# Reworked start-up: input transpose banks, first weight loads, vector-table DMAs and the opening products

A Trainium2 kernel in raw Bass, reviewed for correctness before it was run.

## The reference

~~~python
import jax, jax.numpy as jnp
from jax import lax
import numpy as np
D_MODEL = 1024
BATCH = 1
SEQ = 256
DEPTH = 1
N_HEADS = 8
HEAD_DIM = 64
ATTN_WIDTH = N_HEADS * HEAD_DIM
CONV_WIDTH = D_MODEL // 2
CONV_KERNEL = 31
MOBA_BLOCK = 256
MOBA_TOPK = 3
Q_CHUNK = 64
D_FF = 4 * D_MODEL
EPS = 1e-6
IN_COLS = 3 * ATTN_WIDTH + 2 * CONV_WIDTH + 2 * D_MODEL
kernel_name = "hybrid_moba_conformer_conv_block"
def rmsnorm(x, g):
    xf = x.astype(jnp.float32)
    y = xf * lax.rsqrt(jnp.mean(xf * xf, axis=-1, keepdims=True) + EPS)
    return (y * g.astype(jnp.float32)).astype(x.dtype)
def layernorm(x, g, b):
    xf = x.astype(jnp.float32)
    mu = jnp.mean(xf, axis=-1, keepdims=True)
    var = jnp.mean(jnp.square(xf - mu), axis=-1, keepdims=True)
    y = (xf - mu) * lax.rsqrt(var + EPS)
    return (y * g.astype(jnp.float32) + b.astype(jnp.float32)).astype(x.dtype)
def gather_blocks(blocks, idx):
    return jax.vmap(jax.vmap(lambda bl, ix: bl[ix]))(blocks, idx)
def moba_attention(q, k, v):
    b, h, s, dh = q.shape
    nb = -(-s // MOBA_BLOCK)
    s_pad = nb * MOBA_BLOCK
    pad = [(0, 0), (0, 0), (0, s_pad - s), (0, 0)]
    kb = jnp.pad(k, pad).reshape(b, h, nb, MOBA_BLOCK, dh)
    vb = jnp.pad(v, pad).reshape(b, h, nb, MOBA_BLOCK, dh)
    scale = dh ** -0.5
    k_mean = jnp.mean(kb.astype(jnp.float32), axis=3)
    gate = jnp.einsum('bhsd,bhnd->bhsn', q.astype(jnp.float32), k_mean)
    q_blk = jnp.arange(s) // MOBA_BLOCK
    past = jnp.arange(nb)[None, :] < q_blk[:, None]
    gate = jnp.where(past, gate, -jnp.inf)
    k_sel = max(1, min(MOBA_TOPK, nb - 1))
    top_val, top_idx = lax.top_k(gate, k_sel)
    sel_valid = jnp.isfinite(top_val)
    pos_in_block = jnp.arange(MOBA_BLOCK)
    n_chunks = s // Q_CHUNK
    def chunk(i):
        s0 = i * Q_CHUNK
        qc = lax.dynamic_slice_in_dim(q, s0, Q_CHUNK, axis=2)
        idx = lax.dynamic_slice_in_dim(top_idx, s0, Q_CHUNK, axis=2)
        ok = lax.dynamic_slice_in_dim(sel_valid, s0, Q_CHUNK, axis=2)
        k_g = gather_blocks(kb, idx)
        v_g = gather_blocks(vb, idx)
        own = s0 // MOBA_BLOCK
        k_own = lax.dynamic_index_in_dim(kb, own, axis=2, keepdims=False)
        v_own = lax.dynamic_index_in_dim(vb, own, axis=2, keepdims=False)
        l_sel = jnp.einsum('bhcd,bhckld->bhckl', qc, k_g).astype(jnp.float32) * scale
        l_sel = jnp.where(ok[..., None], l_sel, -jnp.inf)
        l_own = jnp.einsum('bhcd,bhld->bhcl', qc, k_own).astype(jnp.float32) * scale
        qpos = s0 + jnp.arange(Q_CHUNK)
        causal = (own * MOBA_BLOCK + pos_in_block)[None, :] <= qpos[:, None]
        l_own = jnp.where(causal, l_own, -jnp.inf)
        logits = jnp.concatenate([l_sel.reshape(b, h, Q_CHUNK, k_sel * MOBA_BLOCK), l_own], axis=-1)
        p = jax.nn.softmax(logits, axis=-1)
        p_sel = p[..., :k_sel * MOBA_BLOCK].reshape(b, h, Q_CHUNK, k_sel, MOBA_BLOCK)
        p_own = p[..., k_sel * MOBA_BLOCK:]
        o = (jnp.einsum('bhckl,bhckld->bhcd', p_sel, v_g.astype(jnp.float32))
             + jnp.einsum('bhcl,bhld->bhcd', p_own, v_own.astype(jnp.float32)))
        return o.astype(q.dtype)
    out = lax.map(chunk, jnp.arange(n_chunks))
    return out.transpose(1, 2, 0, 3, 4).reshape(b, h, s, dh)
def conformer_conv(u, w_dw, b_dw, ln_g, ln_b):
    a, g = jnp.split(u, 2, axis=-1)
    z = a * jax.nn.sigmoid(g)
    z = lax.conv_general_dilated(
        z, w_dw[:, None, :].astype(z.dtype), window_strides=(1,),
        padding=[(CONV_KERNEL - 1, 0)],
        dimension_numbers=('NWC', 'WIO', 'NWC'),
        feature_group_count=CONV_WIDTH) + b_dw
    z = layernorm(z, ln_g, ln_b)
    return jax.nn.silu(z)
def setup_inputs(seed: int = 0) -> dict:
    key = jax.random.key(seed)
    ks = jax.random.split(key, 20)
    n = jax.random.normal
    f = jnp.float32
    return {
        "x": n(ks[0], (BATCH, SEQ, D_MODEL), f),
        "g_mix": 1.0 + 0.02 * n(ks[1], (DEPTH, D_MODEL), f),
        "w_in": n(ks[2], (DEPTH, D_MODEL, IN_COLS), f) * D_MODEL ** -0.5,
        "b_glu": 0.02 * n(ks[3], (DEPTH, 2 * CONV_WIDTH), f),
        "w_dw": n(ks[4], (DEPTH, CONV_KERNEL, CONV_WIDTH), f) * CONV_KERNEL ** -0.5,
        "b_dw": 0.02 * n(ks[5], (DEPTH, CONV_WIDTH), f),
        "ln_g": 1.0 + 0.02 * n(ks[6], (DEPTH, CONV_WIDTH), f),
        "ln_b": 0.02 * n(ks[7], (DEPTH, CONV_WIDTH), f),
        "w_conv_pw": n(ks[8], (DEPTH, CONV_WIDTH, D_MODEL), f) * CONV_WIDTH ** -0.5,
        "b_conv_pw": 0.02 * n(ks[9], (DEPTH, D_MODEL), f),
        "w_attn_up": n(ks[10], (DEPTH, ATTN_WIDTH, D_MODEL), f) * ATTN_WIDTH ** -0.5,
        "w_out": n(ks[11], (DEPTH, D_MODEL, D_MODEL), f) * D_MODEL ** -0.5,
        "g_ffn": 1.0 + 0.02 * n(ks[12], (DEPTH, D_MODEL), f),
        "w_ff1": n(ks[13], (DEPTH, D_MODEL, D_FF), f) * D_MODEL ** -0.5,
        "w_ff2": n(ks[14], (DEPTH, D_FF, D_MODEL), f) * D_FF ** -0.5,
        "g_final": 1.0 + 0.02 * n(ks[15], (D_MODEL,), f),
    }
def reference(x, g_mix, w_in, b_glu, w_dw, b_dw, ln_g, ln_b, w_conv_pw, b_conv_pw,
              w_attn_up, w_out, g_ffn, w_ff1, w_ff2, g_final):
    b, s, _ = x.shape
    c_q = ATTN_WIDTH
    c_k = 2 * ATTN_WIDTH
    c_v = 3 * ATTN_WIDTH
    c_u = c_v + 2 * CONV_WIDTH
    c_ga = c_u + D_MODEL
    for l in range(DEPTH):
        h = rmsnorm(x, g_mix[l])
        proj = h @ w_in[l]
        q = proj[..., :c_q].reshape(b, s, N_HEADS, HEAD_DIM).transpose(0, 2, 1, 3)
        k = proj[..., c_q:c_k].reshape(b, s, N_HEADS, HEAD_DIM).transpose(0, 2, 1, 3)
        v = proj[..., c_k:c_v].reshape(b, s, N_HEADS, HEAD_DIM).transpose(0, 2, 1, 3)
        u = proj[..., c_v:c_u] + b_glu[l]
        gate_a = jax.nn.sigmoid(proj[..., c_u:c_ga])
        gate_c = jax.nn.sigmoid(proj[..., c_ga:])
        o = moba_attention(q, k, v).transpose(0, 2, 1, 3).reshape(b, s, ATTN_WIDTH)
        branch_a = o @ w_attn_up[l]
        cz = conformer_conv(u, w_dw[l], b_dw[l], ln_g[l], ln_b[l])
        branch_c = cz @ w_conv_pw[l] + b_conv_pw[l]
        merged = gate_a * branch_a + gate_c * branch_c
        x = x + merged @ w_out[l]
        h = rmsnorm(x, g_ffn[l])
        x = x + jnp.square(jax.nn.relu(h @ w_ff1[l])) @ w_ff2[l]
    return rmsnorm(x, g_final)
_drawn_inputs = setup_inputs
def setup_inputs(seed=0):
    import zlib
    import numpy as np
    out = dict(_drawn_inputs(seed))
    spreads = {}
    factors = {'g_mix': 6.01,
     'b_glu': 8.0,
     'b_dw': 12.966,
     'ln_g': 26.14,
     'ln_b': 26.5,
     'b_conv_pw': 18.977,
     'g_ffn': 8.832,
     'g_final': 8.102}
    for name, (base, spread) in spreads.items():
        noise = np.random.default_rng([zlib.crc32(name.encode()), seed]).standard_normal(out[name].shape)
        drawn = base * np.exp(spread * noise) if base else spread * noise
        out[name] = __import__('jax').numpy.asarray(drawn.astype(out[name].dtype))
    for name, factor in factors.items():
        out[name] = (out[name] * factor).astype(out[name].dtype)
    return out
~~~

## The kernel before

This version passed the check below.

Parts that the change does not touch are left out, as marked.

~~~python
from contextlib import ExitStack
import concourse.bass as bass
from concourse import mybir
P = 128
T = 256
TT = T // P
D = 1024
KD = D // P
HEADS, HD = 8, 64
A = HEADS * HD
C = D // 2
CC = C // P
TAPS = 31
F = 4 * D
W = 512
HK = 4
EPS = 1e-6
SCALE = HD ** -0.5
MASKED = -1e30
SLOTS = 4
WARM = 9
WARM_AGAIN = 5
AHEAD = 3
AHEAD_LOOP = 2
ORDER = [3, 4, 0, 1, 2, 5, 6, 7, 8]
UG, Q, K, V, GA, GC = 1, 2, 3, 4, 5, 7
U_ATTN = 2 * len(ORDER)
U_CONV = U_ATTN + 2
U_OUT = U_CONV + 2
U_FF = U_OUT + 4
FB = F // W
U_LOOP = U_FF + 2
U_LAST = U_LOOP + 4 * (FB - 1)
UNITS = U_LAST + 2
assert U_LOOP % SLOTS == 0
S_VEC = 1
GLU_AT = {2: 0, 4: 1}
S_QT, S_KT = 6, 8
S_ATT = 9
PAIRS = HEADS // 2
S_OLO = S_ATT + 6
S_GATE = 14
S_LN = 16
S_SILU = U_ATTN
CONV = [(tap, c) for tap in range(1, 10) for c in (0, 1)]
CONV += [(tap, c) for tap in range(1, 10) for c in (2, 3)]
CONV += [(tap, c) for tap in range(10, TAPS) for c in range(4)]
CONV_AT = {2: 6, 3: 12, 4: 9, 5: 9, 6: 9, 7: 9, 8: 9, 9: 6, 10: 8, 11: 8, 12: 8, 13: 12, 14: 10, 15: 5}
assert len(CONV) == sum(CONV_AT.values()) == (TAPS - 1) * 4
F32 = mybir.dt.float32
F32R = mybir.dt.float32r
BF16 = mybir.dt.bfloat16
ALU = mybir.AluOpType
ACT = mybir.ActivationFunctionType
AX = mybir.AxisListType
V_BGLU, V_BDW, V_LNG, V_LNB, V_GFFN = 0, 8, 12, 16, 20
VROWS = 28
def conv_share(step):
    first = sum(CONV_AT[m] for m in CONV_AT if m < step)
    return range(first, first + CONV_AT.get(step, 0))
def conv_before(m):
    tap, c = CONV[m]
    return CONV.index((tap - 1, c)) if tap > 1 else None
def build(nc, x, g_mix, w_in, b_glu, w_dw, b_dw, ln_g, ln_b, w_conv_pw, b_conv_pw,
          w_attn_up, w_out, g_ffn, w_ff1, w_ff2, g_final, out):
    x_v = x.rearrange("b (t p) d -> p (b t) d", p=P)
    out_v = out.rearrange("b (t p) d -> p (b t) d", p=P)
    win_v = w_in.rearrange("l (c p) n -> p (l c) n", p=P)
    wattn_v = w_attn_up.rearrange("l (c p) n -> p (l c) n", p=P)
    wconv_v = w_conv_pw.rearrange("l (c p) n -> p (l c) n", p=P)
    wout_v = w_out.rearrange("l (c p) n -> p (l c) n", p=P)
    wff1_v = w_ff1.rearrange("l (c p) n -> p (l c) n", p=P)
    wff2_v = w_ff2.rearrange("l (f c p) n -> (l f) p c n", p=P, c=HK)
    def unit_source(n):
        if n < U_ATTN:
            b, half = divmod(n, 2)
            rows = win_v[:, HK * half:HK * half + HK]
            return rows[:, :, ORDER[b] * W:ORDER[b] * W + W]
        if n < U_OUT:
            v = wattn_v if n < U_CONV else wconv_v
            col = (n - U_ATTN) % 2
            return v[:, :, col * W:col * W + W]
# ... lines 83 to 90 left out
    with ExitStack() as ctx:
        def sb(name, shape, dt=F32):
            return ctx.enter_context(nc.sbuf_tensor(name, shape, dt))
        def sem(name):
            return ctx.enter_context(nc.semaphore(name))
        raw = sb("raw", [P, SLOTS, HK, W])
        w_hi = sb("w_hi", [P, SLOTS, HK, W], F32R)
        w_lo = sb("w_lo", [P, SLOTS, HK, W], F32R)
        a_hi = sb("a_hi", [P, KD, T], F32R)
        a_lo = sb("a_lo", [P, KD, T], F32R)
        b_both = sb("b_both", [P, KD, 2, T], F32R)
        b_hi, b_lo = b_both[:, :, 0], b_both[:, :, 1]
# ... lines 103 to 105 left out
        v_nat = sb("v_nat", [P, TT, A])
        qk_t = sb("qk_t", [P, 2, CC, T])
        probs = sb("probs", [P, 768])
        probs_t = sb("probs_t", [P, 768])
        o_t = sb("o_t", [P, CC, T])
        PAD = TAPS - 1
        z = sb("z", [P, CC, PAD + T])
        conv = sb("conv", [P, CC, T])
        zn = sb("zn", [P, TT, C])
        gmix = sb("gmix", [P, KD])
        vec = sb("vec", [P, VROWS])
        dw = sb("dw", [P, TAPS * CC])
        gfin_bc = sb("gfin_bc", [P, D])
        ident = sb("ident", [P, P])
# ... lines 120 to 129 left out
        ln_var = sb("ln_var", [P, TT])
        smax = sb("smax", [P, PAIRS, 4])
        nbias = sb("nbias", [P, PAIRS, 4])
        psums = sb("psums", [P, PAIRS, 4])
        rinv = sb("rinv", [P, PAIRS, 4])
        gmix_rows = o_t[0:KD, 2, 0:P]
        vec_rows = o_t[0:VROWS, 0, 0:P]
        dw_rows = o_t[0:TAPS * CC, 1, 0:P]
        bias_bc = gfin_bc
        hid = nat[:, 0, :].rearrange("p (c t) -> p c t", c=4)
        hid_sq = nat[:, 1, :].rearrange("p (c t) -> p c t", c=4)
        silu_x = zn[:, :, :].rearrange("p t c -> p (t c)").rearrange("p (c t) -> p c t", c=CC)
        ps = ctx.enter_context(nc.psum_tensor("ps", [P, 8, W], F32))
        TB, SB0 = 4, 6
        def x_chunk(k):
            bank = (4, 5, 2, 3)[k // 2]
            return ps[:, bank, k % 2 * T:k % 2 * T + T]
        def tile_chunks(bank, t):
            return ps[:, bank + t, :].rearrange("p (c t) -> p c t", c=4)
        def o_pair():
            return ps[:, TB + 1, T:2 * T]
        def chunks(bank):
            return ps[:, bank:bank + 2, :].rearrange("p b n -> p (b n)").rearrange("p (c t) -> p c t", c=4)
        raw_full = [sem(f"raw_full{i}") for i in range(SLOTS)]
        x_full = [sem(f"x_full{t}") for t in range(TT)]
        first_full = sem("first_full")
        first_hi = [sem(f"first_hi{k}") for k in range(2)]
        first_lo = sem("first_lo")
        second_full = sem("second_full")
        second_hi = sem("second_hi")
        second_lo = sem("second_lo")
        third_full = sem("third_full")
        third_hi = sem("third_hi")
        third_lo = sem("third_lo")
        fourth_full = sem("fourth_full")
        fourth_hi = sem("fourth_hi")
        fourth_lo = sem("fourth_lo")
        gmix_full = sem("gmix_full")
        gmix_tr = sem("gmix_tr")
        gmix_made = sem("gmix_made")
        zero_made = sem("zero_made")
        tile_done = sem("tile_done")
        vec_full = sem("vec_full")
        bc_full = sem("bc_full")
        hi_made = sem("hi_made")
        lo_made = sem("lo_made")
        used = sem("used")
        const_made = sem("const_made")
# ... lines 178 to 180 left out
        x_tr = sem("x_tr")
        xt_hi = sem("xt_hi")
        xt_lo = sem("xt_lo")
        sq_made = sem("sq_made")
# ... lines 185 to 244 left out
        block = ctx.enter_context(nc.Block())
        def raw_count(n):
            return 16 * (n // SLOTS + 2)
        @block.sync
        def _(sp):
            def load(n, source):
                if n >= SLOTS:
                    sp.wait_ge(lo_made, n - SLOTS + 1)
                sp.dma_start(raw[:, n % SLOTS], source).then_inc(raw_full[n % SLOTS], 16)
            def load_halves(n, rows, full):
                for part in range(2):
                    sp.dma_start(raw[:, n, rows, part * W // 2:(part + 1) * W // 2],
                                 glu_source(n, part)[:, rows]).then_inc(full, 16)
            for t in range(TT):
                sp.dma_start(res[:, t], x_v[:, t]).then_inc(x_full[t], 16)
            load_halves(0, slice(0, 2), first_full)
            load_halves(0, slice(2, HK), raw_full[0])
            load_halves(1, slice(0, 2), second_full)
            load_halves(1, slice(2, HK), raw_full[1])
            load_halves(2, slice(0, 2), third_full)
            load_halves(2, slice(2, HK), raw_full[2])
            load_halves(3, slice(0, 2), fourth_full)
            load_halves(3, slice(2, HK), raw_full[3])
            for n in range(4, U_LOOP):
                load(n, unit_source(n))
                if n == 8:
                    sp.dma_start(bias_bc[:], b_conv_pw.to_broadcast([P, D])).then_inc(bias_full, 16)
                if n == U_LOOP - 1:
                    sp.wait_ge(bias_set, 2 * TT)
                    sp.dma_start(gfin_bc[:], g_final.rearrange("(a d) -> a d", a=1).to_broadcast([P, D])).then_inc(bc_full, 16)
            with sp.Fori(0, FB - 1) as i:
                for j in range(4):
                    if j < 2:
                        source = wff1_v[:, HK * j:HK * j + HK, bass.ds(i * W + W, W)]
                    else:
                        source = wff2_v[bass.ds(i, 1), :, :, (j - 2) * W:(j - 1) * W].rearrange("f p c n -> p (f c) n")
                    sp.wait_ge(lo_made, i * 4 + (U_LOOP + j - SLOTS + 1))
                    sp.dma_start(raw[:, j], source).then_inc(raw_full[j], 16)
            for j in range(2):
                load(U_LAST + j, wff2_v[FB - 1, :, :, j * W:j * W + W])
            for t in range(TT):
                sp.wait_ge(out_made, t + 1)
                sp.dma_start(out_v[:, t, 0:W], res[:, t, 0:W]).then_inc(stored, 16)
            sp.wait_ge(stored, 32 * TT)
        @block.gpsimd
        def _(pool):
# ... lines 291 to 302 left out
            def inverse_root(k, source, count):
                pool.wait_ge(ms_made, count)
                n = source.shape[1]
                nc.gpsimd.tensor_tensor(rstd[:, k, 0:n], source, half_neg[:, 0:n], ALU.pow).then_inc(rstd_made, 1)
            inverse_root(0, ms[:, 0], 1)
            inverse_root(1, ln_var[:], 2)
            for t in range(TT):
                inverse_root(3 + t, ms[:, 2, t:t + 1], 4 + t)
        @block.scalar
        def _(act):
            act.dma_start(gmix_rows, g_mix.rearrange("l (c p) -> (l c) p", p=P)).then_inc(gmix_full, 16)
            def high(n):
                act.wait_ge(raw_full[n % SLOTS], raw_count(n))
                if n >= SLOTS:
                    act.wait_ge(used, n - SLOTS + 1)
                part = slice(0, HK) if n > 3 else slice(2, HK)
                nc.scalar.copy(w_hi[:, n % SLOTS, part], raw[:, n % SLOTS, part]).then_inc(hi_made, 1)
            act.wait_ge(zero_made, 1)
            nc.scalar.activation(first_sig[:], zero_b[:, 0:1], ACT.Sigmoid)
            for row, v in ((V_BGLU, b_glu), (V_BDW, b_dw), (V_LNG, ln_g), (V_LNB, ln_b), (V_GFFN, g_ffn)):
                rows = v.shape[1] // P
                act.dma_start(o_t[row:row + rows, 0, 0:P], v.rearrange("l (c p) -> (l c) p", p=P)).then_inc(vec_full, 16)
            act.dma_start(dw_rows, w_dw.rearrange("l j (c p) -> (l j c) p", p=P)).then_inc(vec_full, 16)
            def square_input(t):
                nc.scalar.activation(nat[:, t], res[:, t], ACT.Square, accum_out=sq_sum[:, 0, t:t + 1]).then_inc(sq_made, 1)
            act.wait_ge(gmix_tr, 1)
            nc.scalar.copy(gmix[:], ps[:, SB0, 0:KD]).then_inc(gmix_made, 1)
            act.wait_ge(gmix_made, 1)
            for pair in range(4):
                act.wait_ge(x_tr, pair + 1)
                for k in (2 * pair, 2 * pair + 1):
                    nc.scalar.activation(a_hi[:, k], x_chunk(k), ACT.Copy, scale=gmix[:, k:k + 1]).then_inc(xt_hi, 1)
                if pair == 1:
                    act.wait_ge(first_full, 32)
                    nc.scalar.copy(w_hi[:, 0, 1], raw[:, 0, 1]).then_inc(first_hi[1], 1)
                    act.wait_ge(x_full[0], 16)
                    square_input(0)
                    high(0)
                if pair == 2:
                    act.wait_ge(second_full, 32)
                    nc.scalar.copy(w_hi[:, 1, 0:2], raw[:, 1, 0:2]).then_inc(second_hi, 1)
            high(1)
            act.wait_ge(third_full, 32)
            nc.scalar.copy(w_hi[:, 2, 0:2], raw[:, 2, 0:2]).then_inc(third_hi, 1)
            act.wait_ge(x_full[1], 16)
            square_input(1)
            high(2)
            act.wait_ge(fourth_full, 32)
            nc.scalar.copy(w_hi[:, 3, 0:2], raw[:, 3, 0:2]).then_inc(fourth_hi, 1)
            def take(b):
                bank = 2 * (b % 2)
                act.wait_ge(used, 2 * b + 2)
                if b == 0:
                    act.wait_ge(rstd_made, 1)
                if b == Q:
                    act.wait_ge(glu_tr, CC)
                if b == GA:
                    dst, fn = gates[:, 0, :, 0:W], ACT.Copy
                elif b < 2 or b in (Q, K):
                    dst, fn = nat[:, :, (b % 2) * W:(b % 2) * W + W], ACT.Copy
                elif b == V:
                    dst, fn = v_nat[:], ACT.Copy
                else:
                    g, col = divmod(b - GA, 2)
                    dst, fn = gates[:, g, :, col * W:col * W + W], ACT.Sigmoid
                for t in range(TT):
                    last = nc.scalar.activation(dst[:, t], ps[:, bank + t], fn, scale=rstd[:, 0, t:t + 1])
                last.then_inc(evac, 1)
            def qk_out(i, bank):
                act.wait_ge(qk_tr, i + 1)
                nc.scalar.copy(qk_t[:, i], chunks(bank)).then_inc(qk_made, 1)
            def exps(p):
                act.wait_ge(nbias_made, p + 1)
# ... lines 376 to 393 left out
            def o_out(p):
                act.wait_ge(pv_done, p + 1)
                nc.scalar.copy(o_t[:, p], o_pair()).then_inc(ot_made, 1)
            def probs_out(p):
                act.wait_ge(p_tr, p + 1)
                if p:
                    act.wait_ge(pv_done, p)
                nc.scalar.copy(probs_t[:], ps[:, TB:TB + 2, :].rearrange("p b n -> p (b n)")[:, 0:768]).then_inc(pt_made, 1)
            def set_bias(col):
                act.wait_ge(bias_full, 16)
                for t in range(TT):
                    act.wait_ge(m_attn, 2 * col + t + 1)
                    nc.scalar.copy(ps[:, 2 * (1 - col) + t], bias_bc[:, col * W:col * W + W]).then_inc(bias_set, 1)
            for n in range(U_LOOP):
                if n == U_ATTN + 1:
                    set_bias(0)
                if n == S_VEC:
                    take(0)
                    act.wait_ge(vec_tr, 1)
                    nc.scalar.copy(vec[:], ps[:, SB0 + 1, 0:VROWS]).then_inc(vec_made, 1)
                    nc.scalar.copy(dw[:], ps[:, SB0 + 1, P:P + TAPS * CC]).then_inc(vec_made, 1)
                    high(AHEAD)
                if n and n + AHEAD < U_LOOP + AHEAD_LOOP and n not in GLU_AT:
                    high(n + AHEAD)
                if n in GLU_AT:
                    act.wait_ge(vec_made, 1)
                    for c in (2 * GLU_AT[n], 2 * GLU_AT[n] + 1):
                        act.wait_ge(glu_tr, c + 1)
                        nc.scalar.activation(conv[:, c], ps[:, TB + c, T:2 * T], ACT.Sigmoid,
                                             bias=vec[:, V_BGLU + CC + c:V_BGLU + CC + c + 1]).then_inc(glu_sig, 1)
                    high(n + AHEAD)
                    act.wait_ge(vec_made, 2)
                    act.wait_ge(const_made, 4)
                    for c in (2 * GLU_AT[n], 2 * GLU_AT[n] + 1):
                        act.wait_ge(z_made, c + 1)
                        nc.scalar.activation(conv[:, c], z[:, c, 0:T], ACT.Identity, scale=dw[:, c:c + 1],
                                             bias=vec[:, V_BDW + c:V_BDW + c + 1]).then_inc(conv_first, 1)
                if n == U_CONV:
                    set_bias(1)
# ... lines 433 to 453 left out
                if n == S_OLO:
                    act.wait_ge(ot_made, PAIRS)
                    nc.scalar.copy(b_hi[:, 0:CC], o_t[:]).then_inc(o_hi, 1)
                if n == S_SILU:
                    for c in range(CC):
                        act.wait_ge(zn_tr, 1)
                        nc.scalar.activation(conv[:, c], chunks(SB0)[:, c], ACT.Sigmoid, bias=vec[:, V_LNB + c:V_LNB + c + 1],
                                             scale=vec[:, V_LNG + c:V_LNG + c + 1]).then_inc(silu_sig, 1)
                    for half in range(2):
                        act.wait_ge(silu_made, half + 1)
                        pair = slice(2 * half, 2 * half + 2)
                        nc.scalar.copy(b_hi[:, CC + 2 * half:CC + 2 * half + 2], silu_x[:, pair]).then_inc(cz_hi, 1)
                if n in (U_CONV + 1, U_OUT):
                    col, bank = n - U_CONV - 1, (TB, SB0)[n - U_CONV - 1]
                    for t in range(TT):
                        act.wait_ge(m_tr, 2 * col + t + 1)
                        nc.scalar.copy(a_hi[:, 4 * col:4 * col + 4, t * P:t * P + P], tile_chunks(bank, t)).then_inc(m_hi, 1)
                if n in (U_OUT + 3, U_FF):
                    half = 0 if n == U_OUT + 3 else 1
                    act.wait_ge(h_tr, half + 1)
                    for c in range(4):
                        k = 4 * half + c
                        nc.scalar.activation(b_hi[:, k], chunks(2 - 2 * half)[:, c], ACT.Copy,
                                             scale=vec[:, V_GFFN + k:V_GFFN + k + 1]).then_inc(h_hi, 1)
                if n == U_FF:
                    for t in range(TT):
# ... lines 480 to 489 left out
            def hidden_high(dst, blocks):
                act.wait_ge(square_made, blocks)
                nc.scalar.copy(dst[:, 0:4], hid_sq).then_inc(f_hi, 1)
            act.wait_ge(sq_made, 2 * TT)
            cross_out(1, U_LOOP)
            with act.Fori(0, FB - 1) as i:
                for j in range(4):
                    slot = (j + AHEAD_LOOP) % SLOTS
                    act.wait_ge(raw_full[slot], i * 16 + raw_count(U_LOOP + j + AHEAD_LOOP))
                    act.wait_ge(used, i * 4 + (U_LOOP + j + AHEAD_LOOP - SLOTS + 1))
                    nc.scalar.copy(w_hi[:, slot], raw[:, slot]).then_inc(hi_made, 1)
                    if j == 0:
                        act.wait_ge(used, i * 4 + U_LOOP)
                        hidden_high(a_hi, i + 1)
                    if j == 1:
                        act.wait_ge(square_made, i + 1)
# ... lines 506 to 514 left out
                nc.scalar.activation(res[:, t, W:D], gates[:, 0, t, W:D], ACT.Copy,
                                     scale=rstd[:, 3 + t, 0:1]).then_inc(out_made_act, 1)
                act.wait_ge(out_made_act, t + 1)
                act.dma_start(out_v[:, t, W:D], res[:, t, W:D]).then_inc(stored, 16)
        @block.vector
        def _(dve):
            def low(n):
                dve.wait_ge(hi_made, n + 1)
                nc.vector.tensor_tensor(w_lo[:, n % SLOTS], raw[:, n % SLOTS], w_hi[:, n % SLOTS].bitcast(F32),
                                        ALU.subtract).then_inc(lo_made, 1)
            nc.vector.memset(zero_b[:], 0.0).then_inc(zero_made, 1)
            def low_pair(n, pair, made):
                part = slice(2 * pair, 2 * pair + 2)
                nc.vector.tensor_tensor(w_lo[:, n, part], raw[:, n, part], w_hi[:, n, part].bitcast(F32),
                                        ALU.subtract).then_inc(made, 1)
            dve.wait_ge(gmix_made, 1)
            for pair in range(4):
                dve.wait_ge(xt_hi, 2 * pair + 2)
                for k in (2 * pair, 2 * pair + 1):
                    nc.vector.scalar_tensor_tensor(out=a_lo[:, k], in0=x_chunk(k), scalar=gmix[:, k:k + 1],
                                                   in1=a_hi[:, k].bitcast(F32), op0=ALU.mult,
                                                   op1=ALU.subtract).then_inc(xt_lo, 1)
                    if k == 0:
                        dve.wait_ge(first_full, 32)
                        nc.vector.tensor_copy(w_hi[:, 0, 0], raw[:, 0, 0]).then_inc(first_hi[0], 1)
                if pair == 0:
                    dve.wait_ge(first_hi[0], 1)
                    dve.wait_ge(first_hi[1], 1)
                    low_pair(0, 0, first_lo)
                if pair == 1:
                    dve.wait_ge(hi_made, 1)
                    low_pair(0, 1, lo_made)
                if pair == 2:
                    dve.wait_ge(second_hi, 1)
                    low_pair(1, 0, second_lo)
                if pair == 3:
                    dve.wait_ge(hi_made, 2)
                    low_pair(1, 1, lo_made)
            dve.wait_ge(third_hi, 1)
            low_pair(2, 0, third_lo)
            dve.wait_ge(sq_made, TT)
            nc.vector.tensor_scalar(ms[:, 0], sq_sum[:, 0, 0:TT], 1.0 / D, EPS, ALU.mult, ALU.add).then_inc(ms_made, 1)
            dve.wait_ge(hi_made, 3)
            low_pair(2, 1, lo_made)
            dve.wait_ge(fourth_hi, 1)
            low_pair(3, 0, fourth_lo)
            dve.wait_ge(hi_made, 4)
            low_pair(3, 1, lo_made)
            def conv_products(step):
                for m in conv_share(step):
                    tap, c = CONV[m]
                    if tap == 1:
                        dve.wait_ge(conv_first, c + 1)
                    else:
                        dve.wait_ge(conv_step, conv_before(m) + 1)
                    w = tap * CC + c
                    nc.vector.scalar_tensor_tensor(out=conv[:, c], in0=z[:, c, tap:tap + T], scalar=dw[:, w:w + 1],
                                                   in1=conv[:, c], op0=ALU.mult, op1=ALU.add).then_inc(conv_step, 1)
            def row_max(p):
# ... lines 574 to 588 left out
            def tile_products(n, t):
                if t == 0:
                    dve.wait_ge(tile_done, n - U_CONV + 1)
                else:
                    dve.wait_ge(used, n + 1)
            for n in range(U_LOOP):
# ... lines 595 to 619 left out
                if n == S_SILU:
                    dve.wait_ge(zn_tr, 1)
                    for half in range(2):
                        dve.wait_ge(silu_sig, 2 * half + 2)
                        for c in (2 * half, 2 * half + 1):
                            nc.vector.tensor_scalar(silu_x[:, c], chunks(SB0)[:, c], vec[:, V_LNG + c:V_LNG + c + 1],
                                                    vec[:, V_LNB + c:V_LNB + c + 1], ALU.mult, ALU.add).then_inc(silu_lin, 1)
                        dve.wait_ge(silu_lin, 2 * half + 2)
                        pair = slice(2 * half, 2 * half + 2)
                        nc.vector.tensor_tensor(silu_x[:, pair], silu_x[:, pair], conv[:, pair], ALU.mult).then_inc(silu_made, 1)
                    for half in range(2):
                        pair = slice(2 * half, 2 * half + 2)
# ... lines 632 to 708 left out
            with dve.Fori(0, FB - 1) as i:
                for j in range(4):
                    slot = (j + AHEAD_LOOP) % SLOTS
                    dve.wait_ge(hi_made, i * 4 + (U_LOOP + j + AHEAD_LOOP + 1))
                    nc.vector.tensor_tensor(w_lo[:, slot], raw[:, slot], w_hi[:, slot].bitcast(F32),
                                            ALU.subtract).then_inc(lo_made, 1)
                    if j == 0:
                        hidden_low(a_hi, a_lo, i + 1)
# ... lines 717 to 743 left out
        def _(pe):
            def transpose(dst, src):
                return nc.tensor.transpose(dst, src, ident[0:src.shape[0], 0:src.shape[0]])
            def transpose_chunks(bank, source):
                for c in range(4):
                    for t in range(TT):
                        last = transpose(chunks(bank)[:, c, t * P:t * P + P], source(t, c))
                return last
            def products(slot, k, hi, lo, bank, t, start, stop, seeded=False):
                dst = ps[:, bank]
                tok = slice(t * P, t * P + P)
                nc.tensor.matmul(dst, lo[:, tok], w_hi[:, slot, k], start=start, stop=False, skip_group_check=seeded)
                nc.tensor.matmul(dst, hi[:, tok], w_hi[:, slot, k], start=False, stop=False, skip_group_check=seeded)
                return nc.tensor.matmul(dst, hi[:, tok], w_lo[:, slot, k], start=False, stop=stop, skip_group_check=seeded)
            def weights(n):
                pe.wait_ge(hi_made, n + 1)
                pe.wait_ge(lo_made, n + 1)
            def unit(n, hi, lo, first, bank, start, stop, between=None, place=HK - 1, tiles=False,
                     seeded=False):
                weights(n)
                for t in range(TT):
                    for k in range(HK):
                        last = products(n % SLOTS, k, hi[:, first + k], lo[:, first + k], bank(t), t,
                                        start and k == 0, stop and k == HK - 1, seeded)
                        if tiles and t == 0 and k == HK - 1:
                            last.then_inc(tile_done, 1)
                        if t == 0 and k == place and between is not None:
                            between()
                last.then_inc(used, 1)
            pe.wait_ge(zero_made, 1)
            for _ in range(WARM):
                nc.tensor.matmul(ps[:, 0], zero_b[:, 0:P], zero_b[:], start=True, stop=True)
            pe.wait_ge(ident_made, 1)
            pe.wait_ge(gmix_full, 16)
            transpose(ps[:, SB0, 0:KD], gmix_rows).then_inc(gmix_tr, 1)
            for t in range(TT):
                pe.wait_ge(x_full[t], 16)
                for k in range(KD):
                    last = transpose(x_chunk(k)[:, t * P:t * P + P], res[:, t, k * P:k * P + P])
                    if t == TT - 1 and k % 2 == 1:
                        last.then_inc(x_tr, 1)
            for _ in range(WARM_AGAIN):
                nc.tensor.matmul(ps[:, 0], zero_b[:, 0:P], zero_b[:], start=True, stop=True)
            def high_products(n, k):
                for t in range(TT):
                    tok = slice(t * P, t * P + P)
                    nc.tensor.matmul(ps[:, t], a_lo[:, HK * n + k, tok], w_hi[:, n, k], start=n == 0 and k == 0, stop=False)
                    nc.tensor.matmul(ps[:, t], a_hi[:, HK * n + k, tok], w_hi[:, n, k], start=False, stop=False)
            def low_products(n, k):
                for t in range(TT):
                    tok = slice(t * P, t * P + P)
                    last = nc.tensor.matmul(ps[:, t], a_hi[:, HK * n + k, tok], w_lo[:, n, k], start=False,
                                            stop=n == 1 and k == HK - 1)
                return last
            for k in (0, 1):
                pe.wait_ge(xt_lo, k + 1)
                pe.wait_ge(first_hi[k], 1)
                high_products(0, k)
            pe.wait_ge(first_lo, 1)
            for k in (0, 1):
                low_products(0, k)
            pe.wait_ge(xt_lo, 4)
            pe.wait_ge(hi_made, 1)
            for k in (2, 3):
                high_products(0, k)
            pe.wait_ge(lo_made, 1)
            for k in (2, 3):
                last = low_products(0, k)
            last.then_inc(used, 1)
            pe.wait_ge(xt_lo, 6)
            pe.wait_ge(second_hi, 1)
            for k in (0, 1):
                high_products(1, k)
            pe.wait_ge(second_lo, 1)
            for k in (0, 1):
                low_products(1, k)
            pe.wait_ge(xt_lo, KD)
            pe.wait_ge(hi_made, 2)
            for k in (2, 3):
                high_products(1, k)
            pe.wait_ge(lo_made, 2)
            for k in (2, 3):
                last = low_products(1, k)
            last.then_inc(used, 1)
            def scores(p):
                for s, at, keys in ((1, 0, 256), (0, 256, 128)):
                    for h in range(2):
                        rows = slice(HD * h, HD * h + HD)
                        last = nc.tensor.matmul(ps[:, SB0 + h, at:at + keys], qk_t[rows, 0, p, s * P:s * P + P],
                                                qk_t[rows, 1, p, 0:keys], start=True, stop=True)
                last.then_inc(scored, 1)
            def probs_transposed(p):
# ... lines 836 to 845 left out
            def values(p):
# ... lines 847 to 849 left out
                for kb in range(2):
                    for h in range(2):
                        head = slice(HD * (2 * p + h), HD * (2 * p + h) + HD)
                        at = 3 * h * P + 2 * P * kb
                        last = nc.tensor.matmul(o_pair()[HD * h:HD * h + HD, kb * P:T], v_nat[:, kb, head],
                                                probs_t[:, at:at + T - kb * P], start=kb == 0, stop=kb == 1)
                last.then_inc(pv_done, 1)
# ... lines 857 to 862 left out
                            col = hb * W + part * (W // 2) + c % 2 * P
                            last = transpose(ps[:, TB + c, part * T + t * P:part * T + t * P + P], nat[:, t, col:col + P])
                    last.then_inc(glu_tr, 1)
            for n in range(1, U_ATTN):
                b, half = divmod(n, 2)
                if half == 0 and b >= 2:
                    pe.wait_ge(evac, b - 1)
                if n == 2:
                    pe.wait_ge(third_lo, 1)
                if n == 3:
                    pe.wait_ge(fourth_lo, 1)
                if n > 1:
                    unit(n, a_hi, a_lo, HK * half, lambda t: 2 * (b % 2) + t, half == 0, half == 1,
                         (lambda: glu_transposed(GLU_AT[n])) if n in GLU_AT else None)
                if n == S_VEC:
                    pe.wait_ge(vec_full, 16 * 6)
                    transpose(ps[:, SB0 + 1, 0:VROWS], vec_rows)
                    transpose(ps[:, SB0 + 1, P:P + TAPS * CC], dw_rows).then_inc(vec_tr, 1)
                if n == S_QT:
                    pe.wait_ge(evac, Q + 1)
                    pe.wait_ge(z_made, CC)
                    transpose_chunks(TB, lambda t, c: nat[:, t, c * P:c * P + P]).then_inc(qk_tr, 1)
                if n == S_KT:
                    pe.wait_ge(evac, K + 1)
                    transpose_chunks(SB0, lambda t, c: nat[:, t, W + c * P:W + c * P + P]).then_inc(qk_tr, 1)
                if S_ATT <= n < S_ATT + PAIRS:
                    if n == S_ATT:
                        pe.wait_ge(qk_made, 2)
                    else:
                        pe.wait_ge(exp_made, n - S_ATT)
                    scores(n - S_ATT)
# ... lines 894 to 899 left out
                if n == S_LN:
                    pe.wait_ge(conv_step, (TAPS - 1) * CC)
                    pe.wait_ge(ot_made, PAIRS)
                    for t in range(TT):
                        for c in range(CC):
                            last = transpose(ps[:, TB + t, c * P:c * P + P], conv[:, c, t * P:t * P + P])
                    last.then_inc(conv_tr, 1)
            def zn_transposed():
                pe.wait_ge(zn_made, 1 + TT)
                transpose_chunks(SB0, lambda t, c: zn[:, t, c * P:c * P + P]).then_inc(zn_tr, 1)
            def merged_transposed(col, bank):
                for t in range(TT):
                    pe.wait_ge(merged, 2 * col + t + 1)
                    for c in range(4):
                        last = transpose(tile_chunks(bank, t)[:, c], nat[:, t, col * W + c * P:col * W + c * P + P])
                    last.then_inc(m_tr, 1)
            def res_transposed(col):
# ... lines 917 to 959 left out
            def hidden_block(i, first):
                for j in range(4):
                    pe.wait_ge(hi_made, i * 4 + (U_LOOP + j + 1))
                    pe.wait_ge(lo_made, i * 4 + (U_LOOP + j + 1))
                    if j < 2:
                        up(j, j, sums=i * 2 if j == 0 else None)
# ... lines 966 to 982 left out
_INS = ['x', 'g_mix', 'w_in', 'b_glu', 'w_dw', 'b_dw', 'ln_g', 'ln_b', 'w_conv_pw', 'b_conv_pw',
        'w_attn_up', 'w_out', 'g_ffn', 'w_ff1', 'w_ff2', 'g_final']
_OUTS = [((1, 256, 1024), 'float32')]
def kernel(**inputs):
# ... lines 987 to 992 left out
    for name in _INS:
        a = _np.ascontiguousarray(inputs[name])
        arrays[f"in_{name}_dram"] = a
        args.append(nc.dram_tensor(f"in_{name}_dram", a.shape, _mybir.dt.from_np(a.dtype), kind="ExternalInput").ap())
    for i, (shape, dtype) in enumerate(_OUTS):
        dt = _mybir.dt.from_np(_np.dtype(dtype))
        args.append(nc.dram_tensor(f"out_{i}_dram", shape, dt, kind="ExternalOutput").ap())
# ... lines 1000 to 1004 left out
~~~

## The change

The change shortens the time before the first projection matmuls. The first two input chunks get a PSUM bank each, so VectorE can split chunk 0 while ScalarE still scales chunk 1. The first weight rows arrive under their own semaphores, and TensorE starts on the high parts before the low parts exist. The small-vector and depthwise-weight loads move from the ScalarE queue to the SP queue, with the 124-row load cut into 112 and 12 rows. The squares for the first norm move later, and there are fewer warm-up matmuls.

~~~diff
--- before.py
+++ after.py
@@ -17,10 +17,10 @@
 EPS = 1e-6
 SCALE = HD ** -0.5
 MASKED = -1e30
 SLOTS = 4
-WARM = 9
-WARM_AGAIN = 5
+WARM = 7
+WARM_AGAIN = 3
 AHEAD = 3
 AHEAD_LOOP = 2
 ORDER = [3, 4, 0, 1, 2, 5, 6, 7, 8]
 UG, Q, K, V, GA, GC = 1, 2, 3, 4, 5, 7
@@ -54,8 +54,9 @@
 ACT = mybir.ActivationFunctionType
 AX = mybir.AxisListType
 V_BGLU, V_BDW, V_LNG, V_LNB, V_GFFN = 0, 8, 12, 16, 20
 VROWS = 28
+DW_ROWS = 112
 def conv_share(step):
     first = sum(CONV_AT[m] for m in CONV_AT if m < step)
     return range(first, first + CONV_AT.get(step, 0))
 def conv_before(m):
@@ -141,9 +142,9 @@
         silu_x = zn[:, :, :].rearrange("p t c -> p (t c)").rearrange("p (c t) -> p c t", c=CC)
         ps = ctx.enter_context(nc.psum_tensor("ps", [P, 8, W], F32))
         TB, SB0 = 4, 6
         def x_chunk(k):
-            bank = (4, 5, 2, 3)[k // 2]
+            bank = (4, 5, 2, 2, 3, 3, 7, 7)[k]
             return ps[:, bank, k % 2 * T:k % 2 * T + T]
         def tile_chunks(bank, t):
             return ps[:, bank + t, :].rearrange("p (c t) -> p c t", c=4)
         def o_pair():
@@ -151,9 +152,9 @@
         def chunks(bank):
             return ps[:, bank:bank + 2, :].rearrange("p b n -> p (b n)").rearrange("p (c t) -> p c t", c=4)
         raw_full = [sem(f"raw_full{i}") for i in range(SLOTS)]
         x_full = [sem(f"x_full{t}") for t in range(TT)]
-        first_full = sem("first_full")
+        first_full = [sem(f"first_full{k}") for k in range(2)]
         first_hi = [sem(f"first_hi{k}") for k in range(2)]
         first_lo = sem("first_lo")
         second_full = sem("second_full")
         second_hi = sem("second_hi")
@@ -256,14 +257,20 @@
                     sp.dma_start(raw[:, n, rows, part * W // 2:(part + 1) * W // 2],
                                  glu_source(n, part)[:, rows]).then_inc(full, 16)
             for t in range(TT):
                 sp.dma_start(res[:, t], x_v[:, t]).then_inc(x_full[t], 16)
-            load_halves(0, slice(0, 2), first_full)
+            for k in range(2):
+                load_halves(0, slice(k, k + 1), first_full[k])
             load_halves(0, slice(2, HK), raw_full[0])
             load_halves(1, slice(0, 2), second_full)
             load_halves(1, slice(2, HK), raw_full[1])
             load_halves(2, slice(0, 2), third_full)
             load_halves(2, slice(2, HK), raw_full[2])
+            for row, v in ((V_BGLU, b_glu), (V_BDW, b_dw), (V_LNG, ln_g), (V_LNB, ln_b), (V_GFFN, g_ffn)):
+                rows = v.shape[1] // P
+                sp.dma_start(o_t[row:row + rows, 0, 0:P], v.rearrange("l (c p) -> (l c) p", p=P)).then_inc(vec_full, 16)
+            for rows in (slice(0, DW_ROWS), slice(DW_ROWS, TAPS * CC)):
+                sp.dma_start(dw_rows[rows], w_dw.rearrange("l j (c p) -> (l j c) p", p=P)[rows]).then_inc(vec_full, 16)
             load_halves(3, slice(0, 2), fourth_full)
             load_halves(3, slice(2, HK), raw_full[3])
             for n in range(4, U_LOOP):
                 load(n, unit_source(n))
@@ -318,12 +325,8 @@
                 part = slice(0, HK) if n > 3 else slice(2, HK)
                 nc.scalar.copy(w_hi[:, n % SLOTS, part], raw[:, n % SLOTS, part]).then_inc(hi_made, 1)
             act.wait_ge(zero_made, 1)
             nc.scalar.activation(first_sig[:], zero_b[:, 0:1], ACT.Sigmoid)
-            for row, v in ((V_BGLU, b_glu), (V_BDW, b_dw), (V_LNG, ln_g), (V_LNB, ln_b), (V_GFFN, g_ffn)):
-                rows = v.shape[1] // P
-                act.dma_start(o_t[row:row + rows, 0, 0:P], v.rearrange("l (c p) -> (l c) p", p=P)).then_inc(vec_full, 16)
-            act.dma_start(dw_rows, w_dw.rearrange("l j (c p) -> (l j c) p", p=P)).then_inc(vec_full, 16)
             def square_input(t):
                 nc.scalar.activation(nat[:, t], res[:, t], ACT.Square, accum_out=sq_sum[:, 0, t:t + 1]).then_inc(sq_made, 1)
             act.wait_ge(gmix_tr, 1)
             nc.scalar.copy(gmix[:], ps[:, SB0, 0:KD]).then_inc(gmix_made, 1)
@@ -331,23 +334,24 @@
             for pair in range(4):
                 act.wait_ge(x_tr, pair + 1)
                 for k in (2 * pair, 2 * pair + 1):
                     nc.scalar.activation(a_hi[:, k], x_chunk(k), ACT.Copy, scale=gmix[:, k:k + 1]).then_inc(xt_hi, 1)
+                if pair == 0:
+                    act.wait_ge(first_full[1], 32)
+                    nc.scalar.copy(w_hi[:, 0, 1], raw[:, 0, 1]).then_inc(first_hi[1], 1)
                 if pair == 1:
-                    act.wait_ge(first_full, 32)
-                    nc.scalar.copy(w_hi[:, 0, 1], raw[:, 0, 1]).then_inc(first_hi[1], 1)
-                    act.wait_ge(x_full[0], 16)
-                    square_input(0)
                     high(0)
                 if pair == 2:
                     act.wait_ge(second_full, 32)
                     nc.scalar.copy(w_hi[:, 1, 0:2], raw[:, 1, 0:2]).then_inc(second_hi, 1)
             high(1)
             act.wait_ge(third_full, 32)
             nc.scalar.copy(w_hi[:, 2, 0:2], raw[:, 2, 0:2]).then_inc(third_hi, 1)
+            act.wait_ge(x_full[0], 16)
+            square_input(0)
+            high(2)
             act.wait_ge(x_full[1], 16)
             square_input(1)
-            high(2)
             act.wait_ge(fourth_full, 32)
             nc.scalar.copy(w_hi[:, 3, 0:2], raw[:, 3, 0:2]).then_inc(fourth_hi, 1)
             def take(b):
                 bank = 2 * (b % 2)
@@ -526,18 +530,17 @@
             def low_pair(n, pair, made):
                 part = slice(2 * pair, 2 * pair + 2)
                 nc.vector.tensor_tensor(w_lo[:, n, part], raw[:, n, part], w_hi[:, n, part].bitcast(F32),
                                         ALU.subtract).then_inc(made, 1)
+            dve.wait_ge(first_full[0], 32)
+            nc.vector.tensor_copy(w_hi[:, 0, 0], raw[:, 0, 0]).then_inc(first_hi[0], 1)
             dve.wait_ge(gmix_made, 1)
             for pair in range(4):
-                dve.wait_ge(xt_hi, 2 * pair + 2)
                 for k in (2 * pair, 2 * pair + 1):
+                    dve.wait_ge(xt_hi, k + 1 if pair == 0 else 2 * pair + 2)
                     nc.vector.scalar_tensor_tensor(out=a_lo[:, k], in0=x_chunk(k), scalar=gmix[:, k:k + 1],
                                                    in1=a_hi[:, k].bitcast(F32), op0=ALU.mult,
                                                    op1=ALU.subtract).then_inc(xt_lo, 1)
-                    if k == 0:
-                        dve.wait_ge(first_full, 32)
-                        nc.vector.tensor_copy(w_hi[:, 0, 0], raw[:, 0, 0]).then_inc(first_hi[0], 1)
                 if pair == 0:
                     dve.wait_ge(first_hi[0], 1)
                     dve.wait_ge(first_hi[1], 1)
                     low_pair(0, 0, first_lo)
@@ -551,12 +554,12 @@
                     dve.wait_ge(hi_made, 2)
                     low_pair(1, 1, lo_made)
             dve.wait_ge(third_hi, 1)
             low_pair(2, 0, third_lo)
+            dve.wait_ge(hi_made, 3)
+            low_pair(2, 1, lo_made)
             dve.wait_ge(sq_made, TT)
             nc.vector.tensor_scalar(ms[:, 0], sq_sum[:, 0, 0:TT], 1.0 / D, EPS, ALU.mult, ALU.add).then_inc(ms_made, 1)
-            dve.wait_ge(hi_made, 3)
-            low_pair(2, 1, lo_made)
             dve.wait_ge(fourth_hi, 1)
             low_pair(3, 0, fourth_lo)
             dve.wait_ge(hi_made, 4)
             low_pair(3, 1, lo_made)
@@ -783,23 +786,26 @@
                     if t == TT - 1 and k % 2 == 1:
                         last.then_inc(x_tr, 1)
             for _ in range(WARM_AGAIN):
                 nc.tensor.matmul(ps[:, 0], zero_b[:, 0:P], zero_b[:], start=True, stop=True)
+            def half_products(n, k, a, start=False):
+                for t in range(TT):
+                    nc.tensor.matmul(ps[:, t], a[:, HK * n + k, t * P:t * P + P], w_hi[:, n, k], start=start, stop=False)
             def high_products(n, k):
-                for t in range(TT):
-                    tok = slice(t * P, t * P + P)
-                    nc.tensor.matmul(ps[:, t], a_lo[:, HK * n + k, tok], w_hi[:, n, k], start=n == 0 and k == 0, stop=False)
-                    nc.tensor.matmul(ps[:, t], a_hi[:, HK * n + k, tok], w_hi[:, n, k], start=False, stop=False)
+                half_products(n, k, a_lo)
+                half_products(n, k, a_hi)
             def low_products(n, k):
                 for t in range(TT):
                     tok = slice(t * P, t * P + P)
                     last = nc.tensor.matmul(ps[:, t], a_hi[:, HK * n + k, tok], w_lo[:, n, k], start=False,
                                             stop=n == 1 and k == HK - 1)
                 return last
             for k in (0, 1):
+                pe.wait_ge(xt_hi, k + 1)
+                pe.wait_ge(first_hi[k], 1)
+                half_products(0, k, a_hi, start=k == 0)
                 pe.wait_ge(xt_lo, k + 1)
-                pe.wait_ge(first_hi[k], 1)
-                high_products(0, k)
+                half_products(0, k, a_lo)
             pe.wait_ge(first_lo, 1)
             for k in (0, 1):
                 low_products(0, k)
             pe.wait_ge(xt_lo, 4)
@@ -874,9 +880,9 @@
                 if n > 1:
                     unit(n, a_hi, a_lo, HK * half, lambda t: 2 * (b % 2) + t, half == 0, half == 1,
                          (lambda: glu_transposed(GLU_AT[n])) if n in GLU_AT else None)
                 if n == S_VEC:
-                    pe.wait_ge(vec_full, 16 * 6)
+                    pe.wait_ge(vec_full, 16 * 7)
                     transpose(ps[:, SB0 + 1, 0:VROWS], vec_rows)
                     transpose(ps[:, SB0 + 1, P:P + TAPS * CC], dw_rows).then_inc(vec_tr, 1)
                 if n == S_QT:
                     pe.wait_ge(evac, Q + 1)
~~~

## The check

The check is the build for the chip, then a run in the instruction-level simulator with its race detector on. The run must end, and the outputs must be finite and agree with the reference within bounds. The ways it can end:

A. it passes
B. a data race: two accesses to the same memory (SBUF, PSUM or DRAM) that nothing orders, a PSUM bank conflict among them
C. a semaphore race: a wait that different increments can meet, or an increment or clear that is not ordered with a wait and can change what the wait sees
D. deadlock or hang: instructions wait on each other for ever, whether the build finds the cycle, the simulator stops, or the run times out
E. NaN or inf turns up in an output or on the way
F. wrong values: finite, but they differ from the reference by more than the check allows
G. a read of memory that was never written or still holds another tile's data, or an access out of bounds
H. the build refuses the kernel: no space, an operand or instruction that the hardware rules do not allow, or a check of the builder such as low-precision accumulation
I. the chip stops the program with an error

## The review, before the run

**PSUM banks of the input transposes (highest risk).** `(4, 5, 2, 2, 3, 3, 7, 7)[k]` puts chunk 0 in bank 4, chunk 1 in bank 5, chunks 2–3 in bank 2, 4–5 in bank 3 and 6–7 in bank 7. The column half is still `k % 2 * T`, so no two chunks overlap. The gmix transpose has bank 6 and the warm-up matmuls have bank 0.

- TensorE against readers: `x_tr` reaches 1 after t=1, k=1. TensorE then writes banks 2, 3 and 7 while ScalarE reads 4 and 5. Each later pair is released only when its own bank is complete.
- ScalarE against VectorE: the PSUM page of the Trainium skill says that even two reads of one bank and quadrant by different engines collide. The looser wait, `k + 1 if pair == 0`, applies only to chunks 0 and 1, which are in different banks. Pairs 1–3 share a bank and keep `2 * pair + 2`, so ScalarE has left the bank by then.
- Bank 7 again: the vec and dw transposes write it at `n == S_VEC`. TensorE has already passed `pe.wait_ge(xt_lo, KD)`. All eight VectorE reads are therefore finished, and through `xt_hi` the ScalarE reads too.
- Banks 2 and 3 are next written at n=2, and banks 4 and 5 by the GLU transposes at n=2. Both come after the same wait.

**Accumulation groups.** `half_products(0, k, a_hi, start=k == 0)` opens banks 0 and 1 once each, over all 128 partitions and 512 columns. Every later product has start=False, including `high_products` with its default. The stop remains at `n == 1 and k == HK - 1` for both t. Each k still gets lo·hi, hi·hi and hi·lo once, so only the summation order changes.

**Operands of the first products.** `a_hi[:, k]` is covered by `pe.wait_ge(xt_hi, k + 1)`, `w_hi[:, 0, k]` by `first_hi[k]`, and `a_lo` by `xt_lo`. `low_products` follows `first_lo`.

**First weight rows.** Each `first_full[k]` receives two DMAs of 16, and both waits ask for 32. VectorE reads `raw[:, 0, 0]` after `first_full[0]`. In `low_pair(0, 0, first_lo)` it also reads row 1. That DMA is ordered through ScalarE's wait on `first_full[1]` and then `first_hi[1]`, the same transitive pattern that `hi_made` already uses. `raw_full[0]` still totals 32.

**Vector tables.** Five row loads plus two dw loads give 7 × 16 = 112, which matches `16 * 7`. Rows 0–111 and 112–123 cover all 124 rows, disjointly on both sides. Vec uses chunk 0 of `o_t`, dw chunk 1 and gmix chunk 2. ScalarE overwrites `o_t` only in `o_out`, long after `vec_tr`, so the move to SP leaves no unordered write.

**ScalarE and VectorE order.** ScalarE now runs third_hi, square 0, `high(2)`, square 1, fourth_hi. VectorE waits for third_hi, `hi_made` 3, `sq_made` 2, then fourth_hi. The orders agree, and ScalarE waits on no VectorE result in that stretch. `take(0)` needs `rstd_made`, fed by `ms_made`, which VectorE signals before it waits for `hi_made` 4. No cycle forms. `take(0)` overwrites `nat` only after that chain, which includes both squares.

**VectorE's new early wait** on `first_full[0]` depends only on SP DMAs that have no preceding wait.

**GLU banks 6 and 7 at n=4.** `weights(4)` needs `hi_made` 5. ScalarE makes it after copying vec and dw out of bank 7. This is unchanged.

**Shapes and numerics.** `slice(k, k + 1)` gives [128, 1, 256] on both sides. Slicing an AP by partition is already done with `o_pair()`. One added semaphore is no burden. Fewer warm-up matmuls alter no data.

Least trust goes to bank 7, now shared in turn by input chunks 6–7, the vector tables and the GLU transposes. The `xt_lo` and `hi_made` waits close it.

A 93%, B 3%, C 1%, D 1%, E 0.3%, F 0.7%, G 0.4%, H 0.5%, I 0.1%

Forecast: A

## The result

The version passed the check. It also gave the right result on a Trainium2 chip.

## An earlier try

An earlier version of this change failed with a data race:

~~~text
PsumBankConflict: PSUM bank conflict (core 0): DVE READ(ps) and the earlier Activation READ(ps) both use PSUM bank 4, partitions 0-31, and nothing orders them: the earlier instruction is Activation instruction #5 and engine DVE is only synchronized with Activation instructions through #4. Two engines may not access one 2048-byte PSUM bank within the same 32-partition quadrant at the same time, reads included and whether or not their bytes overlap (here partitions 0-127 on Activation and 0-127 on DVE): the bank is one single-ported RAM per partition and the hardware does not arbitrate. On trn2 the NEFF runs to completion and NRT reports TRAINIUM_NC_ERROR_TYPE_PSUM_COLLISION (NRT_EXEC_COMPLETED_WITH_ERR, code 1004), a colliding read can return corrupted data and a colliding Activation or DVE write is mostly dropped; measured for every pairing of a PE write, an Activation read or write and a DVE read or write in one block, clean across quadrants and across banks. Order the two with a semaphore wait, or put them on different banks. (neuron-cc's scheduler fences such pairs, in a pass concourse does not run; Tile serializes the accesses to each PSUM bank.)
[cut]
~~~

From that version to this one:

~~~diff
--- before.py
+++ after.py
@@ -137,19 +137,19 @@
         vec_rows = o_t[0:VROWS, 0, 0:P]
         dw_rows = o_t[0:TAPS * CC, 1, 0:P]
         bias_bc = gfin_bc
         hid = nat[:, 0, :].rearrange("p (c t) -> p c t", c=4)
         hid_sq = nat[:, 1, :].rearrange("p (c t) -> p c t", c=4)
         silu_x = zn[:, :, :].rearrange("p t c -> p (t c)").rearrange("p (c t) -> p c t", c=CC)
         ps = ctx.enter_context(nc.psum_tensor("ps", [P, 8, W], F32))
         TB, SB0 = 4, 6
         def x_chunk(k):
-            bank = (4, 5, 2, 3)[k // 2]
+            bank = (4, 5, 2, 2, 3, 3, 7, 7)[k]
             return ps[:, bank, k % 2 * T:k % 2 * T + T]
         def tile_chunks(bank, t):
             return ps[:, bank + t, :].rearrange("p (c t) -> p c t", c=4)
         def o_pair():
             return ps[:, TB + 1, T:2 * T]
         def chunks(bank):
             return ps[:, bank:bank + 2, :].rearrange("p b n -> p (b n)").rearrange("p (c t) -> p c t", c=4)
         raw_full = [sem(f"raw_full{i}") for i in range(SLOTS)]
         x_full = [sem(f"x_full{t}") for t in range(TT)]
@@ -530,19 +530,19 @@
             def low_pair(n, pair, made):
                 part = slice(2 * pair, 2 * pair + 2)
                 nc.vector.tensor_tensor(w_lo[:, n, part], raw[:, n, part], w_hi[:, n, part].bitcast(F32),
                                         ALU.subtract).then_inc(made, 1)
             dve.wait_ge(first_full[0], 32)
             nc.vector.tensor_copy(w_hi[:, 0, 0], raw[:, 0, 0]).then_inc(first_hi[0], 1)
             dve.wait_ge(gmix_made, 1)
             for pair in range(4):
                 for k in (2 * pair, 2 * pair + 1):
-                    dve.wait_ge(xt_hi, k + 1)
+                    dve.wait_ge(xt_hi, k + 1 if pair == 0 else 2 * pair + 2)
                     nc.vector.scalar_tensor_tensor(out=a_lo[:, k], in0=x_chunk(k), scalar=gmix[:, k:k + 1],
                                                    in1=a_hi[:, k].bitcast(F32), op0=ALU.mult,
                                                    op1=ALU.subtract).then_inc(xt_lo, 1)
                 if pair == 0:
                     dve.wait_ge(first_hi[0], 1)
                     dve.wait_ge(first_hi[1], 1)
                     low_pair(0, 0, first_lo)
                 if pair == 1:
                     dve.wait_ge(hi_made, 1)
~~~

## Which parts matter

Each of these was run through the same check:

- the change without its part at lines 266 to 325 (from `load_halves(3, slice(0, 2), fourth_full)`) of the kernel before: deadlocked ("DeadlockException: Deadlock detected! / simulate(): machine quiescent with 17 timeline(s) still parked — deadlock: /   core 0 I-1226: parked on DeviceAcquire { device: Engine { engine: PE, component: WAIT_STAGE }, role: OTHER, parts: DeviceParts { mask: 65535, mode: 0 } }")
- the change without its part at lines 787 to 878 (from `def high_products(n, k):`) of the kernel before: failed with a semaphore race ("SemaphoreRace: PE (I-1225) waits for semaphore $125 vec_full >= 96, which can be met by SP (I-68) (incremented it to 16), SP (I-69) (incremented it to 32), SP (I-70) (incremented it to 48), SP (I-71) (incremented it to 64), SP (I-72) (incremented it to 80), SP (I-73) (incremented it to 96) and also by SP (I-69) (incremented it to 32), SP (I-70) (incremented it to 48), SP (I-71) (incremented it to 64), SP (I-72) (incremented it to 80), SP (I-73) (incremented it to 96), SP (I-74) (incremented it to 112): on hardware the wait may pass after either.")

## Why

**Bank sharing during the input split.** This is the riskiest place, and the earlier try decides it. That try had the old map, `(4, 5, 2, 3)[k // 2]`, with `dve.wait_ge(xt_hi, k + 1)`. Bank 4 then held chunks 0 and 1.

After ScalarE's first `xt_hi`, VectorE could read chunk 0 while ScalarE read chunk 1. The columns differ, but the bank and quadrants are the same. The tool reported two reads of bank 4 with DVE "only synchronized with Activation instructions through #4", the earlier read being #5.

The passing version changes two lines together. `(4, 5, 2, 2, 3, 3, 7, 7)[k]` gives chunks 0 and 1 a bank each, and `k + 1 if pair == 0 else 2 * pair + 2` keeps the loose wait for those two only. Each of pairs 1 to 3 has both its chunks in one bank, so there VectorE waits until ScalarE has finished both chunks. The new map with `k + 1` for every pair should bring the conflict back in bank 2 (not run).

**Bank 7 reused.** Chunks 6 and 7 are read there by both engines, and TensorE later writes the vector tables there. `pe.wait_ge(xt_lo, KD)` lies between. The eighth `xt_lo` follows VectorE's last read, and VectorE had waited for `xt_hi` 8, so ScalarE's reads are over too.

**The count of `vec_full`.** There are now five row loads and two pieces of `dw_rows`: 7 × 16 = 112, which `pe.wait_ge(vec_full, 16 * 7)` asks for. Both runs with a part left out bear on this count.

- With the old products and old wait put back, the tool reported `vec_full >= 96`, listing SP increments up to 112. Any six of the seven loads could satisfy that wait, so at least one load could still be in flight.
- With the loads left on the ScalarE queue, only six DMAs increment the semaphore. TensorE then waits for 112 and can get 96. That run deadlocked; the printed line names TensorE but no semaphore, so the cause rests on the count.

**Opening the accumulation.** `half_products(0, k, a_hi, start=k == 0)` is now the first product into banks 0 and 1, and the `a_lo` half and `high_products` run with start False. If start had stayed on the `a_lo` half, that matmul would have overwritten the first hi·hi product. The Trainium skill's page on PSUM says such a loss raises no error on the chip (not run).

**Early operands.** The first products wait on `pe.wait_ge(xt_hi, k + 1)` and `first_hi[k]`. The `a_lo` half waits on `xt_lo`. Each `first_full[k]` gets two DMAs of 16, and both readers ask for 32. `low_pair(0, 0, first_lo)` also reads raw row 1, which it reaches through `first_hi[1]`.

**Order of the squares.** ScalarE signals third_hi, square 0, `hi_made` 3, square 1, fourth_hi without waiting on VectorE in that stretch. No cycle can close there.

**What the evidence does not settle.** No run isolates the split of `first_full`, the moved start flag, the later squares or the shorter warm-up. The run that put back the old products also put back the old wait, so it says nothing of the products alone.

## On a chip

The version also gave the right result on a Trainium2 chip, so correctness there rests on a run and not only on the simulator. Whether the shorter warm-up and earlier products save time is not shown; the Trainium skill's page on TensorE says the array runs at half rate until it has been busy for some microseconds, which a check of values does not measure.

## The review in hindsight

The forecast was right. The deciding step was to read the new wait against the new bank map: "The looser wait, `k + 1 if pair == 0`, applies only to chunks 0 and 1, which are in different banks." It went by bank and quadrant rather than by column, and counted two readers as a conflict. The earlier try failed on exactly that rule.

The count "7 × 16 = 112" was the second useful step, and the run with the old wait confirms, and the deadlock fits, that the loads and the wait must change together. For the wait, the review checked only that the two numbers match. It did not say that too low a wait fails as well, because any six of seven loads can meet 96.

Naming bank 7 as the least trusted place was reasonable, but the earlier try's conflict was in bank 4, under the heading that the review had marked as the highest risk.

## What to carry to other kernels

When a wait is loosened so that one engine follows another chunk by chunk through PSUM, list the bank of every chunk: two reads of one bank and quadrant by different engines need an order even when their columns differ. Before loosening the wait, check every chunk that the leading engine can have reached while the follower reads, not just the next one: none of them may lie in the bank and quadrant being read.
When a DMA is split or moved, recount every increment on its semaphore. A wait above the total hangs, and a wait below the total can pass with one or more loads still in flight.
